# A change to a kernel

A Trainium2 kernel in raw Bass. Each change is traced through the code before it is run; then its result is given, and at the end why.

## The inputs

From the reference program:

~~~python
D_MODEL = 2048
BATCH = 1
SEQ = 256
DEPTH = 1
ATTN_WIDTH = D_MODEL // 2
HEAD_DIM_ATTN = 128
N_HEADS_ATTN = ATTN_WIDTH // HEAD_DIM_ATTN
DILATION_PATTERNS = ((128, 1), (512, 4), (2048, 16))
RET_WIDTH = D_MODEL // 2
N_HEADS_RET = 4
RET_V_DIM = RET_WIDTH // N_HEADS_RET
RET_QK_DIM = RET_V_DIM // 2
RET_CHUNK = 128
MIX_WIDTH = ATTN_WIDTH + RET_WIDTH
IN_SPLIT_SIZES = (ATTN_WIDTH, ATTN_WIDTH, ATTN_WIDTH, ATTN_WIDTH,
                  N_HEADS_RET * RET_QK_DIM, N_HEADS_RET * RET_QK_DIM, RET_WIDTH, RET_WIDTH)
IN_PROJ_WIDTH = sum(IN_SPLIT_SIZES)
IN_SPLIT_IDX = tuple(int(i) for i in np.cumsum(IN_SPLIT_SIZES)[:-1])
NORM_EPS = 1e-6
MASK_VALUE = -1e30
DEPTH_2 = 2
N_A = DEPTH_2 // 2
N_B = DEPTH_2 - N_A
A_QK_DIM = 128
A_V_DIM = 2 * A_QK_DIM
A_HEADS = D_MODEL // A_V_DIM
A_WIDTH = A_HEADS * A_V_DIM
B_HEAD_DIM = 128
B_HEADS = D_MODEL // B_HEAD_DIM
B_WIDTH = B_HEADS * B_HEAD_DIM
BLOCK = 128
NEG = -1e30
EPS = 1e-5
_drawn_inputs = setup_inputs
def setup_inputs(seed=0):
    out = dict(first_inputs(seed))
    for name, value in second_inputs(seed + 1).items():
        if name != "x":
            out[name + "_2"] = value
    return out
def setup_inputs(seed=0):
    import zlib
    import numpy as np
    out = dict(_drawn_inputs(seed))
    spreads = {}
    factors = {'norm_gain': 8.0,
     'b_ada': 3.62,
     'final_gain': 2.694,
     'b_mod_2': 5.839,
     'a_lam_k2_2': 8.0,
     'a_subln_g_2': 8.0,
     'kv_b_mod_2': 8.0}
    for name, (base, spread) in spreads.items():
        noise = np.random.default_rng([zlib.crc32(name.encode()), seed]).standard_normal(out[name].shape)
        drawn = base * np.exp(spread * noise) if base else spread * noise
        out[name] = __import__('jax').numpy.asarray(drawn.astype(out[name].dtype))
    for name, factor in factors.items():
        out[name] = (out[name] * factor).astype(out[name].dtype)
    return out
~~~

## The kernel

This version passes the check below. Parts that the changes do not touch are left out, as marked.

~~~python
import math
from contextlib import ExitStack
import numpy as np
import concourse.bass as bass
from concourse import mybir
F32 = mybir.dt.float32
F32R = mybir.dt.float32r
ALU = mybir.AluOpType
ACT = mybir.ActivationFunctionType
P = 128
D = 2048
SEQ = 256
TT = SEQ // P
KT = D // P
CHUNK = 512
STEP_KT = 2
STEPS = KT // STEP_KT
SLOTS = 8
LEAD = 4
GEMV_RING = 3
HEAD_RING = 5
TURN_BANKS = 4
TURNS = KT // 2
# ... lines 24 to 26 left out
FOX_HEADS = 16
HEAD = 128
WIDE = 256
QK_SCALE = HEAD ** -0.5
# ... lines 31 to 33 left out
NORM_EPS = 1e-6
EPS = 1e-5
LAM_INIT = 0.8 - 0.6 * math.exp(-0.3 * 0)
DN_ALPHA = (2.0 * 2) ** 0.25
(ADA_SHIFT, ADA_SCALE, ADA_GATE, A_SHIFT, A_SCALE, A_GATE, KV_SHIFT, KV_SCALE, B_SHIFT, B_SCALE,
# ... lines 39 to 45 stand in the diff
STEP_AT = {h: s for s, h in enumerate(STEP_HALVES)}
# ... lines 47 to 56 stand in the diff
SHORT = STEPS // 2
FIRST_PAIR = 2
HEAD_STEPS = 2 * HALF_KT
HEAD_TILES = 2 * KT
# ... lines 61 to 68 left out
VEC_FINAL = VEC_BIAS + MODS * KT
VEC_LN_G, VEC_LN_B = VEC_FINAL + KT, VEC_FINAL + 2 * KT
VECS = VEC_FINAL + 3 * KT
GATES = (ADA_GATE, A_GATE, B_GATE)
# ... lines 73 to 79 stand in the diff
        m, j = divmod(n - HEAD_STEPS, SHORT)
        return FIRST_ORDER[m], 0, m, j
# ... lines 82 to 112 left out
    for pair in range(PAIRS):
# ... lines 114 to 132 left out
def two_blocks(nc, a, out):
    UNITS = [DIL_HEADS + RET_HEADS, 2 * DIFF_HEADS, FOX_HEADS]
# ... lines 135 to 148 left out
        return 0 <= u < UNITS[layer] and not is_ret(layer, u) and (layer != 1 or u % 2 == 1)
    T = t_uses(UNITS, has_probs)
# ... lines 151 to 157 stand in the diff
        def sb(name, shape, dt=F32):
            return ctx.enter_context(nc.sbuf_tensor(name, shape, dt))
        def psum(name, shape):
            return ctx.enter_context(nc.psum_tensor(name, shape, F32))
        def sem(name):
            return ctx.enter_context(nc.semaphore(name))
# ... lines 164 to 169 stand in the diff
        with nc.sbuf_tensor("raw", [P, SLOTS, STEP_KT, CHUNK], F32) as raw:
            pass
        w_lo = sb("w_lo", [P, SLOTS, STEP_KT, CHUNK], F32R)
        gw = sb("gw", [P, GEMV_RING, D])
# ... lines 174 to 176 left out
        mod = sb("mod", [P, MODS, KT])
        scales = sb("scales", [P, 4, KT])
        kv_shift = sb("kv_shift", [P, KT])
        qk_t = sb("qk_t", [P, 2, 4 * P])
        probs = sb("probs", [P, 4 * 384])
        probs_t = sb("probs_t", [P, 2, 4 * P])
        bias = sb("bias", [P, 2, TT * SEQ])
        neg_max = sb("neg_max", [P, 4, TT])
        den = sb("den", [P, 4, TT])
        rden = sb("rden", [P, 4, TT])
        stats = sb("stats", [P, TT, 4, 6])
        moments = sb("moments", [P, TT, 2])
# ... lines 189 to 194 stand in the diff
        wf_hi = sb("wf_hi", [P, KT, FOX_HEADS], F32R)
        wf_lo = sb("wf_lo", [P, KT, FOX_HEADS], F32R)
        w_forget = probs[:, 512:512 + KT * FOX_HEADS].rearrange("p (k n) -> p k n", n=FOX_HEADS)
        ident = sb("ident", [P, P])
# ... lines 199 to 204 left out
        side = sb("side", [P, 2, CHUNK])
        banks = [psum(f"bank{i}", [P, CHUNK]) for i in range(8)]
        acc_banks, t_bank, s_banks, o_bank = banks[0:4], banks[4], banks[5:7], banks[7]
# ... lines 208 to 213 left out
        raw_landed = [sem(f"raw_landed{i}") for i in range(SLOTS)]
# ... lines 215 to 218 left out
        hi_ready = sem("hi_ready")
        lo_ready = sem("lo_ready")
        half_used = sem("half_used")
        parted = sem("parted")
        evacuated = sem("evacuated")
        gated = sem("gated")
        gate_stored = sem("gate_stored")
        gate_landed = sem("gate_landed")
        mod_ready = sem("mod_ready")
        tile_done = sem("tile_done")
# ... lines 229 to 236 left out
        summed = sem("summed")
        measured = sem("measured")
        gemv_used = sem("gemv_used")
        t_ready = sem("t_ready")
        t_free = sem("t_free")
        turned = sem("turned")
        turned_hi = sem("turned_hi")
        turned_lo = sem("turned_lo")
        shifted = sem("shifted")
# ... lines 246 to 257 left out
        scales_ready = sem("scales_ready")
# ... lines 259 to 266 left out
        normed = sem("normed")
        resid_ready = sem("resid_ready")
        var_ready = sem("var_ready")
        root_ready = sem("root_ready")
        squared = sem("squared")
# ... lines 272 to 277 stand in the diff
            eng.wait_ge(s, value)
        def decay_table(h):
            return area[:, K, h // 2, 1024 + (h % 2) * 512:1024 + (h % 2) * 512 + 512]
# ... lines 281 to 324 left out
        def turn_bank(m, r):
            return banks[4 + r % TURN_BANKS]
# ... lines 327 to 387 left out
        def _(pool):
# ... lines 389 to 406 left out
            def inverse_root(key):
                if key[0] == "head":
                    _, layer, u = key
                    n = HEAD_ROOTS[key]
                    pool.wait_ge(squared, TT * (n + 1))
                    nc.gpsimd.tensor_scalar(mean_sq[:], square_sums[:], 1.0 / WIDE, EPS if layer == 1 else NORM_EPS,
                                            ALU.mult, ALU.add).then_inc(meaned, 1)
                    pool.wait_ge(meaned, n + 1)
                elif key[0] == "x":
                    pool.wait_ge(consts_ready, 1)
                    pool.wait_ge(x_squared, TT)
# ... lines 418 to 431 stand in the diff
                for h in range(PAIR_STEPS):
                    for at, g in steps:
                        if h <= at < h + 1 and g + GEMV_RING < MODS * KT:
# ... lines 435 to 443 left out
            pool.wait_ge(raw_landed[1], 16)
# ... lines 445 to 453 left out
        def _(pe):
# ... lines 455 to 505 left out
            def turn_round(m, src, r):
                wait(pe, turned_lo, TURNS * (m - 1) + (r - TURN_BANKS + 1 if r >= TURN_BANKS else 0))
                bank = turn_bank(m, r)
                for k in range(2):
                    for tt in range(TT):
                        kt = 2 * r + k
                        last = nc.tensor.transpose(bank[:, k * SEQ + tt * P:k * SEQ + (tt + 1) * P],
                                                   src[:, tt, kt * P:(kt + 1) * P], ident[:])
                last.then_inc(turned, 1)
            def half(i, p0, c, j):
                if j == 0:
                    wait(pe, evacuated, i * 4 + (4 * p0 + 2 * c - 2))
                pe.wait_ge(lo_ready, i * 16 + (16 * p0 + STEPS * c + j + 1))
                products(c, j)
            def products(c, j):
                for k in range(STEP_KT):
# ... lines 522 to 537 stand in the diff
                    for j in range(STEPS - LEAD, STEPS):
                        if tt == 0:
                            pe.wait_ge(lo_ready, PAIR_STEPS * p + STEPS + j + 1)
                        for k in range(STEP_KT):
                            last = tile_products(1, j, k, tt)
                        if tt == TT - 1:
# ... lines 544 to 549 stand in the diff
                        for j in range(STEPS):
                            half(i, p0, c, j)
            def turn_and_pair(m, src, t_used):
                p = TURN_PAIR[m]
                pe.wait_ge(t_free, t_used)
                for r in range(TURN_BANKS):
                    turn_round(m, src, r)
                for c in range(2):
                    for j in range(STEPS):
                        if c == 0:
                            pe.wait_ge(turned_hi, TURNS * (m - 1) + j + 1)
                            pe.wait_ge(turned_lo, TURNS * (m - 1) + j + 1)
                        half(0, p, c, j)
                        if c == 0 and j < 2:
                            turn_round(m, src, TURN_BANKS + 2 * j)
                            turn_round(m, src, TURN_BANKS + 2 * j + 1)
# ... lines 566 to 677 left out
            for n in range(HEAD_STEPS, PAIR_STEPS * ATTENTION_PAIR[0]):
                short(n)
            attention_pair(4)
            attention_pair(5)
# ... lines 682 to 699 stand in the diff
            turn_and_pair(5, resid, T[("forget",)] + 1)
            attention_pair(24)
            attention_pair(25)
# ... lines 703 to 709 stand in the diff
            act.dma_start(ident[:], a["t_ident"]).then_inc(ident_landed, 16)
            def split_high(half, j, landed):
                b = j % LEAD
                act.wait_ge(raw_landed[j % SLOTS], landed)
                wait(act, half_used, half + (1 - LEAD))
                nc.scalar.copy(w_hi[:, b], raw[:, j % SLOTS]).then_inc(hi_ready, 1)
            def chunk_halves(i, scale, chunk, js):
                for j in js:
                    split_high(i * (STEPS * scale) + (STEPS * chunk + j), j,
                               i * (16 * scale) + 16 * (chunk + 1))
            def decay_powers(n):
                act.wait_ge(decay_ready, 1)
                act.wait_ge(head_lo, KT)
                wait(act, decay_used, n)
                nc.scalar.activation(side[:, 0], probs_t[:, 0], ACT.Exp, scale=decay[:, n:n + 1])
                nc.scalar.activation(side[:, 1], probs_t[:, 1], ACT.Exp,
                                     scale=decay[:, 4 + n:5 + n]).then_inc(decay_exped, 1)
            def keep(dst_of, scale):
                def copy_out(i, p0, c):
                    for tt in range(TT):
                        nc.scalar.activation(dst_of(i, p0, c, tt), acc_banks[2 * c + tt][:], ACT.Copy,
                                             scale=scale).then_inc(evacuated, 1)
                return copy_out
            def silu_gate(layer):
                def copy_out(i, p0, c):
                    for tt in range(TT):
# ... lines 736 to 741 stand in the diff
                    static = isinstance(i, int)
# ... lines 743 to 753 stand in the diff
                        log_sigmoid(1, TT * FOX_HEADS)
                    if copy_out and j == STEPS - 1:
                        act.wait_ge(half_used, i * 16 + (16 * p0 + h + 1))
                        copy_out(i, p0, c)
            def turn_plain(m):
                for r in range(TURNS):
                    act.wait_ge(turned, TURNS * (m - 1) + r + 1)
                    nc.scalar.copy(act_hi[:, 2 * r:2 * r + 2], banks[4 + r % TURN_BANKS][:].rearrange(
                        "p (k t) -> p k t", k=2)).then_inc(turned_hi, 1)
            def turn_scaled(m, n, shift):
                act.wait_ge(scales_ready, n)
                for r in range(TURNS):
                    turn_round(m, n, r, shift)
            def turn_round(m, n, r, shift):
                act.wait_ge(turned, TURNS * (m - 1) + r + 1)
                for k in range(2):
                    kt = 2 * r + k
                    last = nc.scalar.activation(act_hi[:, kt], turn_bank(m, r)[:, k * SEQ:(k + 1) * SEQ],
                                                ACT.Identity, scale=scales[:, n, kt:kt + 1],
                                                bias=shift[:, kt:kt + 1])
                last.then_inc(turned_hi, 1)
# ... lines 775 to 921 left out
            def keep_at(which, first, scale=1.0, col=0):
                return keep(lambda i, p0, c, tt: area[:, which, tt, bass.ds(
                    i * (2 * CHUNK) + (col + (2 * (p0 - first) + c) * CHUNK), CHUNK)], scale)
            def two_pairs(p0, copy_out):
                with act.Fori(0, 2) as i:
                    pair(i, p0, copy_out)
# ... lines 928 to 931 left out
            gate_rows_of(0)
            first_bias(1)
# ... lines 934 to 941 stand in the diff
            pair(0, 15, silu_gate(1))
            pair(0, 16, silu_gate(1))
            first_bias(2)
            turn_plain(3)
            gate_rows_of(1)
# ... lines 947 to 954 stand in the diff
            pair(0, 23, keep_at(Q, 23, QK_SCALE))
            pair(0, 24, keep_at(Q, 23, QK_SCALE))
# ... lines 957 to 964 left out
        def _(dve):
            chain = [0]
            def link(ins):
                chain[0] += 1
                ins.then_inc(dve_chain, 1)
                dve.wait_ge(dve_chain, chain[0])
            def chunk_halves(i, scale, chunk, js):
                for j in js:
# ... lines 973 to 978 stand in the diff
                nc.vector.tensor_tensor(w_lo[:, j % SLOTS], raw[:, j % SLOTS], w_hi[:, j % LEAD].bitcast(F32),
                                        ALU.subtract).then_inc(lo_ready, 1)
            def gemv_step(g):
# ... lines 982 to 985 left out
                nc.vector.tensor_tensor_reduce(out=w, in0=w, in1=c_act[:].rearrange("p (t n) -> p t n", t=TT),
                                               scale=1.0, scalar=0.0, op0=ALU.mult,
# ... lines 988 to 1080 left out
            def gate_y(layer):
                heads = ((4, 8, 10, 12), (2, 4, 6, 8), (4, 8, 12, 16))[layer]
                def take(i, p0, c):
                    p1 = p0 - GATE_PAIR[layer]
                    dve.wait_ge(finished, OUT0[layer] + heads[2 * p1 + c])
                    for tt in range(TT):
                        y = area[:, Q, tt, bass.ds(i * (2 * CHUNK) + (2 * p1 + c) * CHUNK, CHUNK)]
                        dve.wait_ge(evacuated, i * 4 + (4 * p0 + 2 * c + tt + 1))
                        nc.vector.tensor_tensor(y, y, side[:, tt], ALU.mult).then_inc(gated, 1)
                return take
            def add_out(layer):
                first = OUT_PAIR[layer]
                alpha = 1.0 if layer == 0 else DN_ALPHA
                def take(i, p0, c):
                    col = i * (2 * CHUNK) + (2 * (p0 - first) + c) * CHUNK
                    dve.wait_ge(half_used, i * 16 + (16 * p0 + STEPS * (c + 1)))
                    dve.wait_ge(gate_landed, 16 * (layer + 1))
                    for tt in range(TT):
                        nc.vector.tensor_tensor(side[:, tt], acc_banks[2 * c + tt][:], area[:, K, 0, bass.ds(col, CHUNK)],
                                                ALU.mult).then_inc(evacuated, 1)
                    for tt in range(TT):
                        x = resid[:, tt, bass.ds(col, CHUNK)]
# ... lines 1103 to 1108 stand in the diff
                                           resid[:, tt, bass.ds(col, CHUNK)]).then_inc(measured, 1)
                return take
            def last_out(i, p0, c):
                if c == 0:
                    add_out(2)(i, p0, c)
                    return
                gain, shift = row_places(2)
                half_row = [slice(n * D // 2, (n + 1) * D // 2) for n in range(2)]
# ... lines 1117 to 1123 stand in the diff
                                            ).then_inc(evacuated, 1)
                    dve.wait_ge(evacuated, 4 * p0 + 2 * c + tt + 1)
                    nc.vector.scalar_tensor_tensor(out=resid[:, tt, cols], in0=resid[:, tt, cols], scalar=DN_ALPHA,
# ... lines 1127 to 1133 stand in the diff
                    dve.wait_ge(rows_landed, 16 * 5)
                    for x in half_row:
# ... lines 1136 to 1142 stand in the diff
                                                       scalar=rstd[:, tt:tt + 1], in1=shift[:, x],
                                                       op0=ALU.mult, op1=ALU.add).then_inc(resid_ready, 1)
            def pair(p, take=None, last=False):
                gemv = gemv_steps(p)
                for h in range(PAIR_STEPS):
# ... lines 1148 to 1154 stand in the diff
                        if h <= at < h + 1:
                            gemv_step(g)
                            if g % KT == KT - 1:
                                finish_mod(g // KT)
                    if step:
                        values_step(*step)
                    if (p, h) == (FORGET_PAIR, FORGET_COPY):
                        dve.wait_ge(t_ready, T[("forget_rows",)] + 1)
                        for n, used in enumerate((forget_copied, t_free)):
                            cols = slice(n * P, (n + 1) * P)
# ... lines 1165 to 1168 left out
                    if (p, h) in NORM_ROW_AT:
                        norm_row(*NORM_ROW_AT[p, h])
# ... lines 1171 to 1176 stand in the diff
                    b = vecs[:, VEC_LN_B:VEC_LN_B + KT]
                    link(nc.vector.scalar_tensor_tensor(out=kv_shift[:], in0=mod[:, scale], scalar=1.0, in1=b,
                                                        op0=ALU.add, op1=ALU.mult))
                    link(nc.vector.tensor_tensor(kv_shift[:], kv_shift[:], shift, ALU.add))
                    shift = kv_shift[:]
                if gain is None:
                    nc.vector.tensor_scalar(scales[:, n], mod[:, scale], 1.0, None, ALU.add).then_inc(scales_ready, 1)
                else:
                    nc.vector.scalar_tensor_tensor(out=scales[:, n], in0=mod[:, scale], scalar=1.0,
# ... lines 1186 to 1193 stand in the diff
                    kt = 2 * r + k
                    nc.vector.tensor_scalar(side[:, r % 2, k * SEQ:(k + 1) * SEQ],
# ... lines 1196 to 1202 stand in the diff
                for r in range(TURNS):
                    dve.wait_ge(turned_hi, TURNS * (m - 1) + r + 1)
# ... lines 1205 to 1232 stand in the diff
                dve.wait_ge(rows_landed, 16 * (1, 3, 5)[layer])
                dve.wait_ge(normed, TT * layer + tt + 1)
                if layer == 0:
                    nc.vector.tensor_tensor(x, x, gain, ALU.mult).then_inc(resid_ready, 1)
                else:
                    link(nc.vector.tensor_tensor(x, x, gain, ALU.mult))
                    nc.vector.tensor_tensor(x, x, shift, ALU.add).then_inc(resid_ready, 1)
# ... lines 1240 to 1355 left out
            def make_lambda():
                for n in range(2):
                    nc.vector.tensor_tensor_reduce(
                        out=ls[:].rearrange("p a b -> p (a b)")[:, 0:HEAD], in0=probs[:, n * HEAD:(n + 1) * HEAD],
                        in1=probs[:, (2 + n) * HEAD:(3 + n) * HEAD], scale=1.0, scalar=0.0, op0=ALU.mult,
                        op1=ALU.add, accum_out=lam[:, n:n + 1]).then_inc(lam_products, 1)
# ... lines 1362 to 1366 left out
            def make_decay_table(h):
                dve.wait_ge(decay_exped, h + 1)
                nc.vector.tensor_tensor(decay_table(h), side[:, 0], side[:, 1], ALU.add).then_inc(decay_used, 1)
            head()
            front()
            pair(5, gate_y(0))
# ... lines 1373 to 1390 stand in the diff
            pair(23)
            pair(24)
# ... lines 1393 to 1399 left out
def weight_steps(inputs):
# ... lines 1401 to 1404 left out
    for n in range(HEAD_STEPS, FRONT_STEPS):
        q, kt0, _, j = short_of(n)
# ... lines 1407 to 1442 left out
~~~

## The check

Each version is built for the chip and then run in the instruction-level simulator with its race detector on. The run must end, and the outputs must be finite and agree with the reference within bounds. A version can fail by a data race, a semaphore race, a deadlock, NaN or inf, wrong values, a read of memory that it has not written, or a refusal by the build. The simulator fills memory that was never written with NaN and refuses most reads of bytes that still belong to an earlier tile.

## Change 1, to the kernel above

~~~diff
--- before.py
+++ after.py
@@ -39,7 +39,7 @@
  B_GATE) = range(11)
 MODS = 11
 PAIRS = 29
-PAIR_TILES = {2: 2, 3: 7, 4: 7, 5: 9, 6: 9, 7: 7, 8: 7, 9: 7, 10: 7, 11: 7, 12: 7, 13: 7, 14: 3, 15: 3, 16: 3, 17: 4,
+PAIR_TILES = {2: 2, 3: 7, 4: 7, 5: 9, 6: 10, 7: 8, 8: 5, 9: 7, 10: 7, 11: 7, 12: 7, 13: 7, 14: 3, 15: 3, 16: 3, 17: 4,
               18: 5, 19: 7, 20: 7, 21: 7, 22: 6, 23: 5, 24: 4, 25: 4, 26: 3}
 PAIR_STEPS = 2 * STEPS
 STEP_HALVES = (2, 5, 8, 11, 14, 17, 20, 23, 24, 26, 28, 30, 32, 34, 36, 38, 40, 42, 44, 46)
@@ -47,10 +47,15 @@
 ATTENTION_PAIR = (4, 14, 24)
 GATE_PAIR = (5, 15, 25)
 OUT_PAIR = (7, 17, 27)
+NORM_PAIR = (8, 18)
+TILE_ROUNDS = ((0, 0), (0, 1), (1, 0), (1, 1), (0, 2), (1, 2), (0, 3), (1, 3))
+BY_ACT = (1, 4)
+BY_DVE = (0, 2, 3, 5, 6, 7)
 TURN_PAIR = (0, 7, 9, 17, 19, 23, 27)
 FORGET_PAIR = 22
 FORGET_COPY, FORGET_TURN, FORGET_SIGMOID = 4, 6, 11
 NORM_ROW_AT = {(10, 3): (0, 0), (10, 10): (0, 1), (20, 3): (1, 0), (20, 10): (1, 1)}
+SQUARES_AT = {(7, 11): 0, (8, 3): 1, (8, 11): 2}
 DECAYS_AT, LAMBDA_AT, C_AT = (3, 1), (3, 4), (5, 1)
 DECAY_TABLE_AT = {(3, 6): 0, (3, 8): 1, (3, 10): 2, (3, 12): 3}
 HALF_KT = KT // 2
@@ -73,7 +78,7 @@
 def gemv_steps(pair):
     n = PAIR_TILES.get(pair, 0)
     first = HEAD_TILES + sum(k for p, k in PAIR_TILES.items() if p < pair)
-    begin, end = {2: (10, 16), 4: (1, 12), 5: (4, 16)}.get(pair, (1, 14))
+    begin, end = {2: (10, 16), 4: (1, 12), 5: (4, 16), 8: (1, 9), 18: (1, 9)}.get(pair, (1, 14))
     return [(begin + i * ((end - begin) / n), first + i) for i in range(n)]
 def short_of(n):
     if n < SECOND_AT:
@@ -151,7 +156,7 @@
     ROOTS = [("x",)]
     for layer in range(3):
         ROOTS += [("head", layer, u) for u in range(UNITS[layer]) if is_normed(layer, u)]
-        ROOTS.append(("norm", layer))
+        ROOTS += [("norm", layer, tt) for tt in range(TT)]
     HEAD_ROOTS = {key: n for n, key in enumerate(k for k in ROOTS if k[0] == "head")}
     ROOTS = {key: n for n, key in enumerate(ROOTS)}
     with ExitStack() as ctx:
@@ -164,6 +169,9 @@
         resid = sb("resid", [P, TT, D])
         act_hi = sb("act_hi", [P, KT, SEQ], F32R)
         act_lo = sb("act_lo", [P, KT, SEQ], F32R)
+        with nc.sbuf_tensor("q_and_k", [P, 2, TT, D], F32), \
+                nc.sbuf_tensor("early_hi", [P, LEAD, STEP_KT, CHUNK], F32R) as early_hi:
+            pass
         area = sb("area", [P, 3, TT, D])
         Q, K, V = 0, 1, 2
         w_hi = sb("w_hi", [P, LEAD, STEP_KT, CHUNK], F32R)
@@ -189,6 +197,8 @@
         mean_sq = sb("mean_sq", [P, TT])
         square_sums = sb("square_sums", [P, TT])
         squares = sb("squares", [P, WIDE])
+        chunk_squares = sb("chunk_squares", [P, TT, 4])
+        most_squares = sb("most_squares", [P, TT])
         rstd = sb("rstd", [P, TT])
         minus_half = sb("minus_half", [P, TT])
         forget = sb("forget", [P, TT * FOX_HEADS])
@@ -272,6 +282,9 @@
         x_squared = sem("x_squared")
         x_meaned = sem("x_meaned")
         meaned = sem("meaned")
+        chunk_squared = sem("chunk_squared")
+        tile_shifted = sem("tile_shifted")
+        tile_shifted_act = sem("tile_shifted_act")
         def wait(eng, s, value):
             if isinstance(value, int) and value <= 0:
                 return
@@ -418,14 +431,13 @@
                     nc.gpsimd.tensor_scalar(mean_sq[:], square_sums[:], 1.0 / D, NORM_EPS,
                                             ALU.mult, ALU.add).then_inc(x_meaned, 1)
                     pool.wait_ge(x_meaned, 1)
-                elif key == ("norm", 2):
+                else:
+                    _, layer = key
                     for tt in range(TT):
-                        pool.wait_ge(var_ready, 2 + tt + 1)
+                        pool.wait_ge(var_ready, TT * layer + tt + 1)
                         nc.gpsimd.tensor_tensor(rstd[:, tt:tt + 1], mean_sq[:, tt:tt + 1], minus_half[:, tt:tt + 1],
                                                 ALU.pow).then_inc(root_ready, 1)
                     return
-                else:
-                    pool.wait_ge(var_ready, key[1] + 1)
                 nc.gpsimd.tensor_tensor(rstd[:], mean_sq[:], minus_half[:], ALU.pow).then_inc(root_ready, 1)
             def loads_after(pair):
                 steps = gemv_steps(pair)
@@ -522,16 +534,16 @@
                     for tt in range(TT):
                         last = tile_products(c, j, k, tt)
                 last.then_inc(half_used, 1)
-            def tile_products(c, j, k, tt):
+            def tile_products(c, j, k, tt, w=None):
                 kt = STEP_KT * j + k
+                w = w_hi[:, j % LEAD] if w is None else w
                 dst = acc_banks[2 * c + tt][:]
                 hi = act_hi[:, kt, tt * P:(tt + 1) * P]
                 lo = act_lo[:, kt, tt * P:(tt + 1) * P]
-                nc.tensor.matmul(dst, hi, w_hi[:, j % LEAD, k], start=(kt == 0), stop=False)
+                nc.tensor.matmul(dst, hi, w[:, k], start=(kt == 0), stop=False)
                 nc.tensor.matmul(dst, hi, w_lo[:, j % SLOTS, k], start=False, stop=False)
-                return nc.tensor.matmul(dst, lo, w_hi[:, j % LEAD, k], start=False, stop=(kt == KT - 1))
-            def last_pair():
-                p = PAIRS - 1
+                return nc.tensor.matmul(dst, lo, w[:, k], start=False, stop=(kt == KT - 1))
+            def tiled_pair(p):
                 for h in range(PAIR_STEPS - LEAD):
                     half(0, p, h // STEPS, h % STEPS)
                 for tt in range(TT):
@@ -544,6 +556,48 @@
                             last.then_inc(half_used, 1)
                     if tt == 0:
                         last.then_inc(tile_done, 1)
+            def tile_round(m, i):
+                tt, q = TILE_ROUNDS[i]
+                wait(pe, turned_lo, TURNS * (m - 1) + (i - TURN_BANKS + 1 if i >= TURN_BANKS else 0))
+                for k in range(4):
+                    kt = 4 * q + k
+                    last = nc.tensor.transpose(turn_bank(m, i)[:, k * P:(k + 1) * P],
+                                               resid[:, tt, kt * P:(kt + 1) * P], ident[:])
+                last.then_inc(turned, 1)
+            def normed_pair(m, layer):
+                p = TURN_PAIR[m]
+                done = TURNS * (m - 1)
+                def tile_step(j, tt):
+                    if tt == 0:
+                        pe.wait_ge(lo_ready, PAIR_STEPS * p + j + 1)
+                    for k in range(STEP_KT):
+                        last = tile_products(0, j, k, tt, early_hi[:, j])
+                    return last
+                pe.wait_ge(t_free, T["end", layer])
+                pe.wait_ge(normed, TT * layer + 1)
+                tile_round(m, 0)
+                tile_round(m, 1)
+                pe.wait_ge(evacuated, 4 * p - 2)
+                for j in range(LEAD):
+                    pe.wait_ge(turned_hi, done + j // 2 + 1)
+                    pe.wait_ge(turned_lo, done + j // 2 + 1)
+                    tile_step(j, 0)
+                    if j == 2:
+                        pe.wait_ge(normed, TT * layer + 2)
+                        tile_round(m, 2)
+                        tile_round(m, 3)
+                for j in range(LEAD):
+                    pe.wait_ge(turned_hi, done + 2 + j // 2 + 1)
+                    pe.wait_ge(turned_lo, done + 2 + j // 2 + 1)
+                    tile_step(j, 1).then_inc(half_used, 1)
+                    if j in (0, 2):
+                        tile_round(m, 4 + j)
+                        tile_round(m, 5 + j)
+                for h in range(LEAD, PAIR_STEPS):
+                    if h < STEPS:
+                        pe.wait_ge(turned_hi, done + 4 + 2 * (h // 2 - 1))
+                        pe.wait_ge(turned_lo, done + 4 + 2 * (h // 2 - 1))
+                    half(0, p, h // STEPS, h % STEPS)
             def pairs(p0, n):
                 with pe.Fori(0, n) as i:
                     for c in range(2):
@@ -682,18 +736,16 @@
             attention_pair(6)
             pe.wait_ge(gated, 8)
             turn_and_pair(1, area[:, Q], T["end", 0])
-            pairs(8, 1)
-            pe.wait_ge(normed, TT)
-            turn_and_pair(2, resid, T["end", 0])
+            tiled_pair(8)
+            normed_pair(2, 0)
             pairs(10, 4)
             attention_pair(14)
             attention_pair(15)
             attention_pair(16)
             pe.wait_ge(gated, 16)
             turn_and_pair(3, area[:, Q], T["end", 1])
-            pairs(18, 1)
-            pe.wait_ge(normed, 2 * TT)
-            turn_and_pair(4, resid, T["end", 1])
+            tiled_pair(18)
+            normed_pair(4, 1)
             pairs(20, 2)
             forget_pair()
             pe.wait_ge(resid_ready, 2 * TT)
@@ -703,7 +755,7 @@
             attention_pair(26)
             pe.wait_ge(gated, 24)
             turn_and_pair(6, area[:, Q], T["end", 2])
-            last_pair()
+            tiled_pair(PAIRS - 1)
         @block.scalar
         def _(act):
             act.dma_start(resid[:, 0], a["x"][0, 0:P]).then_inc(x_landed[0], 16)
@@ -736,6 +788,53 @@
                         wait(act, gated, i * 4 + (8 * layer + 4 * (p0 - GATE_PAIR[layer]) + 2 * c + tt - 1))
                         nc.scalar.activation(side[:, tt], acc_banks[2 * c + tt][:], ACT.Silu).then_inc(evacuated, 1)
                 return copy_out
+            def split_early(p, h):
+                act.wait_ge(raw_landed[h], 16 * (2 * p + 1))
+                nc.scalar.copy(early_hi[:, h], raw[:, h]).then_inc(hi_ready, 1)
+            def square_chunk(n):
+                act.wait_ge(summed, TT * (n + 1))
+                for tt in range(TT):
+                    wait(act, chunk_squared, TT * n + tt)
+                    nc.scalar.activation(probs_t[:, 0], resid[:, tt, n * CHUNK:(n + 1) * CHUNK], ACT.Square,
+                                         accum_out=chunk_squares[:, tt, n:n + 1]).then_inc(chunk_squared, 1)
+            def tile_round(m, n, i, shift):
+                tt, q = TILE_ROUNDS[i]
+                layer = n - 1
+                if i in BY_ACT:
+                    act.wait_ge(turned, TURNS * (m - 1) + i + 1)
+                    wait(act, turned_lo, TURNS * (m - 1) + BY_ACT[0] + 1 if i != BY_ACT[0] else TURNS * (m - 1))
+                    full = probs_t[:, 1]
+                    for k in range(4):
+                        kt = 4 * q + k
+                        last = nc.scalar.activation(full[:, k * P:(k + 1) * P], turn_bank(m, i)[:, k * P:(k + 1) * P],
+                                                    ACT.Identity, scale=scales[:, n, kt:kt + 1],
+                                                    bias=shift[:, kt:kt + 1])
+                    last.then_inc(tile_shifted_act, 1)
+                    act.wait_ge(tile_shifted_act, len(BY_ACT) * layer + BY_ACT.index(i) + 1)
+                else:
+                    act.wait_ge(tile_shifted, len(BY_DVE) * layer + BY_DVE.index(i) + 1)
+                    full = side[:, BY_DVE.index(i) % 2]
+                nc.scalar.copy(act_hi[:, 4 * q:4 * q + 4, tt * P:(tt + 1) * P],
+                               full.rearrange("p (k t) -> p k t", k=4)).then_inc(turned_hi, 1)
+            def turn_tiles(m, n, shift):
+                act.wait_ge(scales_ready, n)
+                def split(j):
+                    k = PAIR_STEPS * TURN_PAIR[m] + j
+                    act.wait_ge(raw_landed[j], 16 * (k // SLOTS + 1))
+                    act.wait_ge(half_used, k + 1 - 2 * LEAD)
+                    nc.scalar.copy(w_hi[:, j % LEAD], raw[:, j]).then_inc(hi_ready, 1)
+                tile_round(m, n, 0, shift)
+                tile_round(m, n, 1, shift)
+                split(4)
+                split(5)
+                tile_round(m, n, 2, shift)
+                tile_round(m, n, 3, shift)
+                tile_round(m, n, 4, shift)
+                split(6)
+                tile_round(m, n, 5, shift)
+                split(7)
+                tile_round(m, n, 6, shift)
+                tile_round(m, n, 7, shift)
             def pair(i, p0, copy_out, last=False):
                 for h in range(PAIR_STEPS):
                     c, j = h // STEPS, h % STEPS
@@ -743,11 +842,17 @@
                     step = steps_of(p0, h) if static else None
                     if step:
                         scores_step(*step)
-                    if not (last and h >= PAIR_STEPS - LEAD):
+                    if static and p0 in NORM_PAIR and h >= PAIR_STEPS - LEAD:
+                        split_early(p0 + 1, h + LEAD - PAIR_STEPS)
+                    elif static and p0 - 1 in NORM_PAIR and h < LEAD:
+                        pass
+                    elif not (last and h >= PAIR_STEPS - LEAD):
                         chunk_halves(i, 2, 2 * p0 + (h + LEAD) // STEPS, [(h + LEAD) % STEPS])
                     if step:
                         exp_step(*step)
                         values_step(*step)
+                    if static and (p0, h) in SQUARES_AT:
+                        square_chunk(SQUARES_AT[p0, h])
                     if static and (p0, h) == C_AT:
                         silu_of_c(2)
                     if static and (p0, h) == (FORGET_PAIR, FORGET_SIGMOID):
@@ -934,8 +1039,9 @@
             turn_plain(1)
             pair(0, 7, None)
             pair(0, 8, None)
-            turn_scaled(2, 1, mod[:, A_SHIFT])
-            two_pairs(9, keep_at(Q, 9, QK_SCALE))
+            turn_tiles(2, 1, mod[:, A_SHIFT])
+            pair(0, 9, keep_at(Q, 9, QK_SCALE))
+            pair(0, 10, keep_at(Q, 9, QK_SCALE))
             two_pairs(11, keep_at(K, 11))
             pair(0, 13, keep_at(V, 13))
             pair(0, 14, keep_at(V, 13))
@@ -947,8 +1053,9 @@
             norm_rows(1)
             pair(0, 17, None)
             pair(0, 18, None)
-            turn_scaled(4, 2, kv_shift[:])
-            two_pairs(19, keep_at(K, 19))
+            turn_tiles(4, 2, kv_shift[:])
+            pair(0, 19, keep_at(K, 19))
+            pair(0, 20, keep_at(K, 19))
             pair(0, 21, keep_at(V, 21))
             pair(0, 22, keep_at(V, 21))
             turn_scaled(5, 3, mod[:, B_SHIFT])
@@ -973,6 +1080,10 @@
                     dve.wait_ge(hi_ready, i * (STEPS * scale) + (STEPS * chunk + j + 1))
                     nc.vector.tensor_tensor(w_lo[:, j % SLOTS], raw[:, j % SLOTS],
                                             w_hi[:, j % LEAD].bitcast(F32), ALU.subtract).then_inc(lo_ready, 1)
+            def split_early(p, h):
+                dve.wait_ge(hi_ready, PAIR_STEPS * p + h + 1)
+                nc.vector.tensor_tensor(w_lo[:, h], raw[:, h], early_hi[:, h].bitcast(F32), ALU.subtract
+                                        ).then_inc(lo_ready, 1)
             def split_low(n):
                 j = n % STEPS
                 dve.wait_ge(hi_ready, n + 1)
@@ -1103,6 +1214,8 @@
                         dve.wait_ge(evacuated, i * 4 + (4 * p0 + 2 * c + tt + 1))
                         nc.vector.scalar_tensor_tensor(out=x, in0=x, scalar=alpha, in1=side[:, tt], op0=ALU.mult,
                                                        op1=ALU.add).then_inc(summed, 1)
+                    if layer == 0:
+                        return
                     for tt in range(TT):
                         dve.wait_ge(summed, i * 4 + (8 * layer + 4 * (p0 - first) + 2 * c + tt + 1))
                         nc.vector.bn_stats(stats[:, tt, 2 * (p0 - first) + c],
@@ -1117,7 +1230,7 @@
                 cols = slice(D - CHUNK, D)
                 for tt in range(TT):
                     if tt == 0:
-                        dve.wait_ge(tile_done, 1)
+                        dve.wait_ge(tile_done, 3)
                     else:
                         dve.wait_ge(half_used, PAIR_STEPS * PAIRS)
                     nc.vector.tensor_tensor(side[:, tt], acc_banks[2 * c + tt][:], area[:, K, 0, cols], ALU.mult
@@ -1127,7 +1240,7 @@
                                                    in1=side[:, tt], op0=ALU.mult, op1=ALU.add).then_inc(summed, 1)
                     dve.wait_ge(summed, 8 * 2 + 6 + tt + 1)
                     nc.vector.bn_stats(stats[:, tt, 3], resid[:, tt, cols]).then_inc(measured, 1)
-                    dve.wait_ge(measured, 8 * 2 + 6 + tt + 1)
+                    dve.wait_ge(measured, TT + 8 + 6 + tt + 1)
                     link(nc.vector.bn_aggr(moments[:, tt], stats[:, tt]))
                     nc.vector.tensor_scalar(mean_sq[:, tt:tt + 1], moments[:, tt, 1:2], EPS, None, ALU.add
                                             ).then_inc(var_ready, 1)
@@ -1136,7 +1249,7 @@
                         nc.vector.scalar_tensor_tensor(out=resid[:, tt, x], in0=resid[:, tt, x],
                                                        scalar=moments[:, tt, 0:1], in1=gain[:, x],
                                                        op0=ALU.subtract, op1=ALU.mult).then_inc(normed, 1)
-                    dve.wait_ge(root_ready, ROOTS[("norm", 2)] + tt + 1)
+                    dve.wait_ge(root_ready, ROOTS["norm", 2, tt] + 1)
                     for n, x in enumerate(half_row):
                         dve.wait_ge(normed, 2 * TT + 2 * tt + n + 1)
                         nc.vector.scalar_tensor_tensor(out=resid[:, tt, x], in0=resid[:, tt, x],
@@ -1148,7 +1261,12 @@
                     step = steps_of(p, h)
                     if step:
                         scores_step(*step)
-                    if not (last and h >= PAIR_STEPS - LEAD):
+                    if p in NORM_PAIR and h >= PAIR_STEPS - LEAD:
+                        if h < PAIR_STEPS - 1:
+                            split_early(p + 1, h + LEAD - PAIR_STEPS)
+                    elif p - 1 in NORM_PAIR and h < LEAD:
+                        pass
+                    elif not (last and h >= PAIR_STEPS - LEAD):
                         chunk_halves(0, 2, 2 * p + (h + LEAD) // STEPS, [(h + LEAD) % STEPS])
                     finish_late(p, h)
                     for at, g in gemv:
@@ -1171,6 +1289,10 @@
                     if take and h % STEPS == STEPS - 1:
                         take(0, p, h // STEPS)
             def turn_scaled(m, n, shift, scale):
+                shift = scale_turn(n, shift, scale)
+                for r in range(TURNS):
+                    turn_round(m, n, r, shift)
+            def scale_turn(n, shift, scale):
                 gain = {0: VEC_GAIN, 1: VEC_FINAL, 2: VEC_LN_G}.get(n)
                 dve.wait_ge(mod_ready, scale - 1)
                 if n == 2:
@@ -1186,8 +1308,7 @@
                                                    in1=vecs[:, gain:gain + KT], op0=ALU.add, op1=ALU.mult
                                                    ).then_inc(scales_ready, 1)
                 dve.wait_ge(scales_ready, n)
-                for r in range(TURNS):
-                    turn_round(m, n, r, shift)
+                return shift
             def turn_round(m, n, r, shift):
                 dve.wait_ge(turned_hi, TURNS * (m - 1) + r + 1)
                 for k in range(2):
@@ -1196,7 +1317,7 @@
                                             turn_bank(m, r)[:, k * SEQ:(k + 1) * SEQ],
                                             scales[:, n, kt:kt + 1], shift[:, kt:kt + 1], ALU.mult, ALU.add
                                             ).then_inc(shifted, 1)
-                dve.wait_ge(shifted, 2 * (TURNS * (n - 1) + r + 1))
+                dve.wait_ge(shifted, 2 * (r + 1))
                 nc.vector.tensor_tensor(act_lo[:, 2 * r:2 * r + 2], side[:, r % 2].rearrange("p (k t) -> p k t", k=2),
                                         act_hi[:, 2 * r:2 * r + 2].bitcast(F32), ALU.subtract).then_inc(turned_lo, 1)
             def turn_plain(m):
@@ -1205,28 +1326,113 @@
                     nc.vector.tensor_tensor(act_lo[:, 2 * r:2 * r + 2],
                                             banks[4 + r % TURN_BANKS][:].rearrange("p (k t) -> p k t", k=2),
                                             act_hi[:, 2 * r:2 * r + 2].bitcast(F32), ALU.subtract).then_inc(turned_lo, 1)
-            def root_mean_square(key, eps):
-                link(nc.vector.tensor_tensor(mean_sq[:], moments[:, :, 0], moments[:, :, 0], ALU.mult))
-                nc.vector.scalar_tensor_tensor(out=mean_sq[:], in0=mean_sq[:], scalar=eps, in1=moments[:, :, 1],
-                                               op0=ALU.add, op1=ALU.add).then_inc(var_ready, 1)
-            def measure(layer):
-                dve.wait_ge(measured, 4 * TT * (layer + 1))
-                nc.vector.bn_aggr(moments[:, 0], stats[:, 0])
-                link(nc.vector.bn_aggr(moments[:, 1], stats[:, 1]))
+            def square_most():
+                dve.wait_ge(chunk_squared, 3 * TT)
+                link(nc.vector.tensor_tensor(most_squares[:], chunk_squares[:, :, 0], chunk_squares[:, :, 1], ALU.add))
+                link(nc.vector.tensor_tensor(most_squares[:], most_squares[:], chunk_squares[:, :, 2], ALU.add))
+                link(nc.vector.tensor_scalar(most_squares[:], most_squares[:], 1.0 / D, NORM_EPS, ALU.mult, ALU.add))
+            def norm_tiles(layer, m, n, shift, scale):
+                p0 = NORM_PAIR[layer]
+                cols = slice(D - CHUNK, D)
+                x = resid[:, :, cols]
+                steps = PAIR_STEPS * (p0 + 1)
                 if layer == 0:
-                    root_mean_square(("norm", layer), NORM_EPS)
-                else:
-                    nc.vector.tensor_scalar(mean_sq[:], moments[:, :, 1], EPS, None, ALU.add).then_inc(var_ready, 1)
-            def norm(layer):
-                measure(layer)
-                dve.wait_ge(root_ready, ROOTS[("norm", layer)] + 1)
-                for tt in range(TT):
-                    x, r = resid[:, tt], rstd[:, tt:tt + 1]
+                    square_most()
+                shift = scale_turn(n, shift, scale)
+                dve.wait_ge(gate_landed, 16 * (layer + 1))
+                def gate_tile(tt):
+                    if tt == 0:
+                        dve.wait_ge(tile_done, layer + 1)
+                    else:
+                        dve.wait_ge(half_used, steps)
+                    nc.vector.tensor_tensor(side[:, tt], acc_banks[2 + tt][:], area[:, K, 0, cols], ALU.mult
+                                            ).then_inc(evacuated, 1)
+                def sum_tile(tt):
+                    dve.wait_ge(evacuated, 4 * p0 + 2 + tt + 1)
+                    nc.vector.scalar_tensor_tensor(out=x[:, tt], in0=x[:, tt], scalar=DN_ALPHA if layer else 1.0,
+                                                   in1=side[:, tt], op0=ALU.mult, op1=ALU.add).then_inc(summed, 1)
+                def measure_tile(tt):
+                    dve.wait_ge(summed, 8 * layer + 6 + tt + 1)
                     if layer == 0:
-                        nc.vector.tensor_scalar(x, x, r, None, ALU.mult).then_inc(normed, 1)
+                        wait(dve, measured, tt)
+                        nc.vector.tensor_tensor_reduce(out=probs_t[:, 0], in0=x[:, tt], in1=x[:, tt], scale=1.0,
+                                                       scalar=0.0, op0=ALU.mult, op1=ALU.add,
+                                                       accum_out=chunk_squares[:, tt, 3:4]).then_inc(measured, 1)
                     else:
-                        nc.vector.tensor_scalar(x, x, moments[:, tt, 0:1], r, ALU.subtract, ALU.mult
+                        nc.vector.bn_stats(stats[:, tt, 3], x[:, tt]).then_inc(measured, 1)
+                def spread_tile(tt):
+                    if layer == 0:
+                        dve.wait_ge(measured, tt + 1)
+                        nc.vector.scalar_tensor_tensor(out=mean_sq[:, tt:tt + 1], in0=chunk_squares[:, tt, 3:4],
+                                                       scalar=1.0 / D, in1=most_squares[:, tt:tt + 1], op0=ALU.mult,
+                                                       op1=ALU.add).then_inc(var_ready, 1)
+                    else:
+                        dve.wait_ge(measured, TT + 6 + tt + 1)
+                        link(nc.vector.bn_aggr(moments[:, tt], stats[:, tt]))
+                        nc.vector.tensor_scalar(mean_sq[:, tt:tt + 1], moments[:, tt, 1:2], EPS, None, ALU.add
+                                                ).then_inc(var_ready, 1)
+                def norm_tile(tt):
+                    dve.wait_ge(root_ready, ROOTS["norm", layer, tt] + 1)
+                    y, r = resid[:, tt], rstd[:, tt:tt + 1]
+                    if layer == 0:
+                        nc.vector.tensor_scalar(y, y, r, None, ALU.mult).then_inc(normed, 1)
+                    else:
+                        nc.vector.tensor_scalar(y, y, moments[:, tt, 0:1], r, ALU.subtract, ALU.mult
                                                 ).then_inc(normed, 1)
+                def shift_round(i):
+                    dve.wait_ge(turned, TURNS * (m - 1) + i + 1)
+                    _, q = TILE_ROUNDS[i]
+                    for k in range(4):
+                        kt = 4 * q + k
+                        last = nc.vector.tensor_scalar(side[:, BY_DVE.index(i) % 2, k * P:(k + 1) * P],
+                                                       turn_bank(m, i)[:, k * P:(k + 1) * P], scales[:, n, kt:kt + 1],
+                                                       shift[:, kt:kt + 1], ALU.mult, ALU.add)
+                    last.then_inc(tile_shifted, 1)
+                def low_round(i):
+                    tt, q = TILE_ROUNDS[i]
+                    dve.wait_ge(turned_hi, TURNS * (m - 1) + i + 1)
+                    if i in BY_ACT:
+                        full = probs_t[:, 1]
+                    else:
+                        full = side[:, BY_DVE.index(i) % 2]
+                    tile = (slice(None), slice(4 * q, 4 * q + 4), slice(tt * P, (tt + 1) * P))
+                    nc.vector.tensor_tensor(act_lo[tile], full.rearrange("p (k t) -> p k t", k=4),
+                                            act_hi[tile].bitcast(F32), ALU.subtract).then_inc(turned_lo, 1)
+                def whole_round(i):
+                    if i in BY_DVE:
+                        shift_round(i)
+                    low_round(i)
+                gate_tile(0)
+                sum_tile(0)
+                measure_tile(0)
+                spread_tile(0)
+                split_early(p0 + 1, LEAD - 1)
+                norm_tile(0)
+                gate_tile(1)
+                shift_round(0)
+                sum_tile(1)
+                low_round(0)
+                measure_tile(1)
+                spread_tile(1)
+                low_round(1)
+                norm_tile(1)
+                chunk = 2 * p0 + 2
+                chunk_halves(0, 2, chunk, (4,))
+                whole_round(2)
+                whole_round(3)
+                whole_round(4)
+                whole_round(5)
+                chunk_halves(0, 2, chunk, (5, 6))
+                whole_round(6)
+                whole_round(7)
+                chunk_halves(0, 2, chunk, (7,))
+            def to_norm(layer, m, n, shift, scale):
+                def take(i, p0, c):
+                    if c == 0:
+                        add_out(layer)(i, p0, c)
+                    else:
+                        norm_tiles(layer, m, n, shift, scale)
+                return take
             def norm_row(layer, tt):
                 gain, shift = row_places(layer)
                 x = resid[:, tt]
@@ -1373,18 +1579,14 @@
             pair(6, gate_y(0))
             turn_plain(1)
             pair(7, add_out(0))
-            pair(8, add_out(0))
-            norm(0)
-            turn_scaled(2, 1, mod[:, A_SHIFT], A_SCALE)
+            pair(8, to_norm(0, 2, 1, mod[:, A_SHIFT], A_SCALE))
             for p in range(9, 15):
                 pair(p)
             pair(15, gate_y(1))
             pair(16, gate_y(1))
             turn_plain(3)
             pair(17, add_out(1))
-            pair(18, add_out(1))
-            norm(1)
-            turn_scaled(4, 2, mod[:, KV_SHIFT], KV_SCALE)
+            pair(18, to_norm(1, 4, 2, mod[:, KV_SHIFT], KV_SCALE))
             for p in range(19, 23):
                 pair(p)
             turn_scaled(5, 3, mod[:, B_SHIFT], B_SCALE)
~~~

### Trace

1. Hunks in order.
 - PAIR_TILES moves gemv tiles among pairs 6, 7 and 8; new tables NORM_PAIR, TILE_ROUNDS, BY_ACT, BY_DVE, SQUARES_AT; pairs 8 and 18 get gemv window (1, 9).
 - ROOTS has one norm entry per tile.
 - `early_hi` overlays `area`; small `chunk_squares` and `most_squares`; three semaphores.
 - Pool takes norm roots per tile.
 - PE: `tile_products` takes `w`; `tiled_pair(p)`; `normed_pair` with `tile_round` on banks 4–7.
 - ACT: `split_early`, `square_chunk`, `tile_round`, `turn_tiles`; pairs 9, 10, 19, 20 become static.
 - DVE: `split_early`, early return in `add_out`, new `tile_done`/`measured`/`shifted` constants, `scale_turn`, `norm_tiles`.

2. Gemv counts. Old 9+7+7 = 23, new 10+8+5 = 23. Tiles through pair 8: 32+2+7+7+9+10+8+5 = 80, so mods 0..4 are done and A_SCALE (4) is ready. The last tile of pair 8 sits at 1+4·1.6 = 7.4, before `norm_tiles` at h=15. KV_SCALE is 7 and needs 128 tiles; 80+35+9+4 = 128 by pair 17. Closed.

3. `early_hi` placement. `q_and_k` takes 2·2·2048·4 = 32 KiB; `early_hi` takes 4·2·512·4 = 16 KiB. `area` then starts where `q_and_k` did and spans 48 KiB, so `early_hi` is exactly `area[:, V]`. Is V live then? Attention in pairs 4–6 and 14–16 reads it on PE; ACT writes `early_hi` at h=12 of pairs 8 and 18, after splits that waited on `half_used` of those pairs. The Trainium skill says matmuls complete in program order, so the reads are over. V is rewritten at pairs 13 and 21, after PE consumed `early_hi` in pairs 9 and 19. Norm rows are another possible tenant: `norm_rows(1)` is issued before pair 17 and read at pair 20. The body of `row_places` is left out, so V cannot be excluded there; its layer argument at least means that the place may vary. This stays a residual doubt.

4. Weight splits, p=9. `split_early(9, h)` waits `raw_landed[h]` for 16·19; step 144+h is load number 18 of its slot, counting from 0. `hi_ready` reaches 145..148, and DVE waits 16·9+h+1. h=15 is skipped in the DVE loop, but `split_early(p0 + 1, LEAD - 1)` issues it. `split(4)` has k=148 and waits `half_used` 141, which is step 140, the last reader of `w_hi` slot 0. `split(7)` waits 144. At pair 9, h=4, chunk 19 j=0 is half 152 and waits 149: step 148 is done with slot 0. Each of `hi_ready` and `lo_ready` gets 16 per pair. Closed.

5. PE accounting. `tiled_pair` runs 12 ordinary halves, then four steps for tile 0 without an increment, `tile_done`, then four for tile 1, each incrementing `half_used`: 16. `normed_pair` gives four increments from `tile_step(j, 1)` and twelve from `half`: 16. `pe.wait_ge(evacuated, 4 * p - 2)` is 34 for p=9, freeing banks 0 and 1, while DVE may still read bank 3; c=1 waits 36. Accumulating tile 0 and tile 1 uses different banks, and transposes go to banks 4–7. No zero region is shared.

6. Rounds. Round 0 is tile 0, kt 0–3, steps 0,1; round 1 is kt 4–7, steps 2,3; rounds 2,3 repeat for tile 1. PE waits done+1, +2, then +3, +4. At h=4 the wait is done+6 (through `(1, 2)`, kt 8–11), at h=6 it is done+8. All operands are covered. Round 4 waits for low round 0 before rewriting bank 4; round 7 for low round 3. Closed.

7. Deadlock? DVE after `norm_tile(1)` waits `hi_ready` for step 4. ACT reaches `split(4)` after rounds 0 and 1, needing turned done+2 and `tile_shifted` 1; `shift_round(0)` comes before `low_round(0)`. PE issues rounds 2,3 after step 2 and `normed` 2, both available from DVE without later rounds. ACT round 4 needs turned done+5, which PE gives after step 0 of tile 1, needing low round 2; DVE makes that in `whole_round(2)`. `split(6)` precedes round 5 on ACT, and DVE wants steps 5,6 after round 5. Rounds 6,7 need only done+4 of hi and lo. The last wait is `split(7)`, before ACT round 6. The graph advances.

8. Shared scratch. `shift_round(0)` rewrites side 0 after `measure_tile(0)` waited for the sum that read it. Round 2 uses side 1 after sum 1 was waited on. Round 3 returns to side 0 after ACT's copy (`turned_hi` waited) and after DVE's own read in `low_round(0)`, which the wait on `measured` in `spread_tile(1)` covers, since `measure_tile(1)` comes after that read. `probs_t[:, 1]` takes round 1, then round 4 after turned_lo done+2. `tile_shifted_act` orders ACT's own write and copy. `low_round` sees `side` through tile_shifted and `turned_hi`. Closed.

9. Layer 0 norm. `square_chunk` at (7,11), (8,3), (8,11) waits summed 2, 4, 6, produced by DVE at (7,7), (7,15), (8,7). `square_most` waits 6 squares, sums three chunks, scales by 1/D and adds eps; the fourth is added in `spread_tile`. The mean square is complete. DVE scales `resid` only after ACT's reads. `probs_t[:, 0]` is ACT's until `chunk_squared` 6, then DVE's.

10. Constants. `measured`: layer 0 gives 2, so layer 1 waits 2+6+tt+1 and layer 2 waits 2+8+6+tt+1. `tile_done` is 1, 2, 3. `var_ready` is 2 per layer, as Pool waits. `shifted` now serves only turn 5, so 2·(r+1) is right. ROOTS positions match two `root_ready` increments per layer.

11. Pool key. `_, layer = key` needs a two-element key; a call iterating ROOTS would break on unpacking. The call is left out. The branch loops over both tiles itself, which fits an explicit `("norm", layer)`.

12. Operands: Pool touches only SBUF; each matmul of `tile_products` pairs F32R operands; PSUM instructions on DVE have one PSUM input. `early_hi` adds no space and the two new tensors add 40 bytes per partition.

13. No fault follows from the printed lines. The riskiest access is `early_hi` over V, closed for attention by `half_used` and PE order, with the unseen norm-row places as the main doubt. The forecast is a pass.

Verdict before the run: it passes the check (chance of passing: 76 in 100).

### Result

The version passed the check. It also gave the right result on a Trainium2 chip.

## Why change 1 passed

A near version failed with a data race:

~~~text
PsumBankConflict: PSUM bank conflict (core 0): Activation READ(bank4) and the earlier DVE READ(bank4) both use PSUM bank 4, partitions 0-31, and nothing orders them: the earlier instruction is DVE instruction #521 and engine Activation is only synchronized with DVE instructions through #516.
[cut]
~~~

From that version to this one (the hunks that bear on the fault; 5 others are left out):

~~~diff
--- before.py
+++ after.py
@@ -798,31 +799,39 @@
                                          accum_out=chunk_squares[:, tt, n:n + 1]).then_inc(chunk_squared, 1)
             def tile_round(m, n, i, shift):
-                act.wait_ge(turned, TURNS * (m - 1) + i + 1)
                 tt, q = TILE_ROUNDS[i]
-                for k in range(4):
-                    kt = 4 * q + k
-                    last = nc.scalar.activation(act_hi[:, kt, tt * P:(tt + 1) * P], turn_bank(m, i)[:, k * P:(k + 1) * P],
-                                                ACT.Identity, scale=scales[:, n, kt:kt + 1], bias=shift[:, kt:kt + 1])
-                last.then_inc(turned_hi, 1)
-                if i in TWICE:
-                    wait(act, turned_lo, TURNS * (m - 1) + TWICE[0] + 1 if i != TWICE[0] else TURNS * (m - 1))
+                layer = n - 1
+                if i in BY_ACT:
+                    act.wait_ge(turned, TURNS * (m - 1) + i + 1)
+                    wait(act, turned_lo, TURNS * (m - 1) + BY_ACT[0] + 1 if i != BY_ACT[0] else TURNS * (m - 1))
+                    full = probs_t[:, 1]
                     for k in range(4):
                         kt = 4 * q + k
-                        last = nc.scalar.activation(probs_t[:, 1, k * P:(k + 1) * P], turn_bank(m, i)[:, k * P:(k + 1) * P],
+                        last = nc.scalar.activation(full[:, k * P:(k + 1) * P], turn_bank(m, i)[:, k * P:(k + 1) * P],
                                                     ACT.Identity, scale=scales[:, n, kt:kt + 1],
                                                     bias=shift[:, kt:kt + 1])
-                    last.then_inc(tile_twice, 1)
+                    last.then_inc(tile_shifted_act, 1)
+                    act.wait_ge(tile_shifted_act, len(BY_ACT) * layer + BY_ACT.index(i) + 1)
+                else:
+                    act.wait_ge(tile_shifted, len(BY_DVE) * layer + BY_DVE.index(i) + 1)
+                    full = side[:, BY_DVE.index(i) % 2]
+                nc.scalar.copy(act_hi[:, 4 * q:4 * q + 4, tt * P:(tt + 1) * P],
+                               full.rearrange("p (k t) -> p k t", k=4)).then_inc(turned_hi, 1)
             def turn_tiles(m, n, shift):
                 act.wait_ge(scales_ready, n)
-                chunk = 2 * TURN_PAIR[m]
+                def split(j):
+                    k = PAIR_STEPS * TURN_PAIR[m] + j
+                    act.wait_ge(raw_landed[j], 16 * (k // SLOTS + 1))
+                    act.wait_ge(half_used, k + 1 - 2 * LEAD)
+                    nc.scalar.copy(w_hi[:, j % LEAD], raw[:, j]).then_inc(hi_ready, 1)
                 tile_round(m, n, 0, shift)
                 tile_round(m, n, 1, shift)
-                chunk_halves(0, 2, chunk, (4, 5))
+                split(4)
+                split(5)
                 tile_round(m, n, 2, shift)
                 tile_round(m, n, 3, shift)
                 tile_round(m, n, 4, shift)
-                chunk_halves(0, 2, chunk, (6,))
+                split(6)
                 tile_round(m, n, 5, shift)
-                chunk_halves(0, 2, chunk, (7,))
+                split(7)
                 tile_round(m, n, 6, shift)
                 tile_round(m, n, 7, shift)
~~~

The place most likely to break is a turned PSUM bank with two readers. DVE's `shift_round` waits only on `turned`, so an ACT read of that bank gated by `turned` alone would be unordered with it. In this version ACT reads PSUM only for rounds 1 and 4. For the other six it waits `act.wait_ge(tile_shifted, len(BY_DVE) * layer + BY_DVE.index(i) + 1)` and copies from `side`. Bank 4 is used by DVE in round 0 and by ACT in round 4; PE rewrites it between them only after `turned_lo` counts low round 0.

The near version's ACT read `turn_bank(m, i)` in every round after `turned` alone. The message names an Activation read of bank 4 against DVE instruction #521, with ACT synchronized only through #516. Likely this is round 0, since ACT's read in round 4 is ordered after DVE's read in round 0 through PE; the near version's DVE hunks and its `TWICE` are not printed. The older `turn_round` was protected by DVE's `dve.wait_ge(turned_hi, ...)` before its PSUM read.

The rule comes from the Trainium skill's PSUM page, and the message agrees: two engines on one bank and quadrant must be ordered, two reads included. The passing version also ran correctly on a chip; the near version's chip behaviour is not run.

The trace in hindsight. The forecast was right. Steps 6 and 8 came nearest to the deciding order: bank reuse through `turned_lo`, and `side` handed over through `tile_shifted` and `turned_hi`. No step asked whether ACT and DVE could read one turned bank at once, which is the fault of the near version; step 12 checked only DVE's PSUM inputs. Step 13 ranked `early_hi` as riskiest instead. Step 3 left the norm rows open because `row_places` is left out, and step 11 guessed the form of the key at an unseen call. The pass shows that the call works and that no overlap spoiled this run's values.

To carry over. When a change splits PSUM evacuation between ScalarE and VectorE, list every reader of each bank and find the wait that orders each cross-engine pair, reads against reads included; a shared wait on the PE's write does not order the readers.
